# A change to a kernel

A Trainium2 kernel in Tile. Each change is traced through the code before it is run; then its result is given, and at the end why.

## The inputs

From the reference program:

~~~python
D_MODEL = 1024
BATCH = 1
SEQ = 1024
DEPTH = 1
SSM_D_INNER = D_MODEL
SSM_HEAD_DIM = 64
SSM_HEADS = SSM_D_INNER // SSM_HEAD_DIM
SSM_GROUPS = 4
SSM_D_STATE = 128
SSM_CONV = 4
SSM_CHUNK = 128
SSM_CONV_DIM = SSM_D_INNER + 2 * SSM_GROUPS * SSM_D_STATE
SB_HEAD_DIM = 128
SB_HEADS = 4
SB_QBLK = 128
NSA_HEAD_DIM = 64
NSA_Q_HEADS = 8
NSA_KV_HEADS = 2
CMP_STRIDE = 16
CMP_LEN = 2 * CMP_STRIDE
SEL_BLOCK = 64
N_SEL = 8
WINDOW = 512
NSA_QBLK = 32
D_FF = 11 * D_MODEL // 4
FFN_CONV = 3
NORM_EPS = 1e-6
NEG = -1e30
BIG = 1e30
IN_SPLIT_SIZES = (SSM_D_INNER, SSM_CONV_DIM, SSM_HEADS, 3 * SB_HEADS * SB_HEAD_DIM,
                  NSA_Q_HEADS * NSA_HEAD_DIM, 6 * NSA_KV_HEADS * NSA_HEAD_DIM, 3 * NSA_Q_HEADS, 3 * D_MODEL)
D_IN = sum(IN_SPLIT_SIZES)
kernel_name = "hybrid_ssd_stickbreak_nsa_block"
~~~

The reference program's inputs, by name, type and shape:

~~~text
x: float32 [1, 1024, 1024]
pre_mix_norm: float32 [1, 1024]
w_in: float32 [1, 1024, 9000]
ssm_conv_w: float32 [1, 4, 2048]
ssm_conv_b: float32 [1, 2048]
ssm_dt_bias: float32 [1, 16]
ssm_a_log: float32 [1, 16]
ssm_d: float32 [1, 16]
ssm_norm: float32 [1, 1024]
cmp_pos_k: float32 [1, 32, 64]
cmp_w1_k: float32 [1, 2048, 64]
cmp_w2_k: float32 [1, 64, 64]
cmp_pos_v: float32 [1, 32, 64]
cmp_w1_v: float32 [1, 2048, 64]
cmp_w2_v: float32 [1, 64, 64]
w_br_ssm: float32 [1, 1024, 1024]
w_br_sb: float32 [1, 512, 1024]
w_br_nsa: float32 [1, 512, 1024]
w_out: float32 [1, 1024, 1024]
post_mix_norm: float32 [1, 1024]
pre_ffn_norm: float32 [1, 1024]
ffn_w_up: float32 [1, 1024, 5632]
ffn_conv_w: float32 [1, 3, 5632]
ffn_conv_b: float32 [1, 5632]
ffn_w_down: float32 [1, 2816, 1024]
post_ffn_norm: float32 [1, 1024]
~~~

## The kernel

This version passes the check below. Parts that the changes do not touch are left out, as marked.

~~~python
import itertools
from contextlib import ExitStack
import numpy as np
import concourse.bass as bass
import concourse.tile as tile
from concourse import mybir
from concourse._compat import with_exitstack
F32 = mybir.dt.float32
R32 = mybir.dt.float32r
BF = mybir.dt.bfloat16
AF = mybir.ActivationFunctionType
OP = mybir.AluOpType
AX = mybir.AxisListType.X
PSUM = bass.MemoryType.PSUM
DRAM = bass.MemoryType.DRAM
T = 1024
DM = 1024
EPS = 1e-6
NEG = -1e30
NFF = 22
HEADS_G = 4
SB_SCALE = 128.0 ** -0.5
PV_PRE, PV_FFN, PV_SSM, PV_D, PV_CW, PV_CB, PV_FW, PV_FB, PV_PM, PV_PF = np.cumsum(
    [0, 8, 8, 8, 8, 64, 16, 132, 44, 8]).tolist()
PV_N = PV_PF + 8
C_ID, C_TI, C_MD, C_ME, C_TS, C_NT, C_NO = [128 * i for i in range(7)]
C_N = 7 * 128
def consts():
# ... lines 29 to 31 left out
    tab = np.concatenate([
# ... lines 33 to 38 left out
        -np.ones((128, 128), f),
    ], axis=1)
    slopes = (2.0 ** -np.arange(1, 9)).astype(f)
    t = np.arange(T)
    aug = np.zeros((2, 64, T), f)
# ... lines 44 to 50 left out
    tq = t.reshape(8, 128).T[:, :, None]
# ... lines 52 to 64 left out
    add = np.where(valid, np.where(forced, f(1e30), f(0)), f(NEG)).astype(f)
    fa = np.stack([fac, add], 1).reshape(8, 128, 32).transpose(1, 0, 2).reshape(128, 256)
    some = (p >= 31).astype(f)[:, None]
    return dict(c_tab=tab, c_aug=aug, c_qa=qa.reshape(128, 192), c_bias=np.ascontiguousarray(bias),
                c_fa=np.ascontiguousarray(fa), c_some=some)
def layout(a):
    def units(w, cols, width=128):
        w = w[:, cols]
        k = w.shape[0] // 128
        u = w.shape[1] // width
        return np.ascontiguousarray(
            w.reshape(k, 128, u, width).transpose(2, 1, 0, 3).reshape(u, 128, k * width))
    def per_channel(v):
        v = v.reshape(-1, v.shape[-1] // 128, 128) if v.ndim > 1 else v.reshape(1, -1, 128)
        return v.transpose(2, 1, 0).reshape(128, -1)
    g = {k: np.asarray(v) for k, v in a.items()}
    x = g.pop("x")[0]
    g = {k: v[0] for k, v in g.items()}
    w = g["w_in"]
    ar = np.arange
    XB, SB, NQ, NK, NG, MG, DT = 1024, 3088, 4624, 5136, 5904, 5928, 3072
    cols = [NK + ar(128), NK + 128 + ar(128)]
    for h in range(4):
        cols += [SB + 512 * s + 128 * h + ar(128) for s in range(3)]
    for q in range(4):
        cols += [XB + 256 * q + ar(256), XB + 1024 + 128 * q + ar(128), XB + 1536 + 128 * q + ar(128),
                 256 * q + ar(256)]
    cols += [MG + ar(3072)]
    wfm = units(w, np.concatenate(cols))
    tm = np.concatenate([NQ + ar(512), NK + 256 + ar(128), NK + 512 + ar(128), NK + 384 + ar(128),
                         NK + 640 + ar(128), DT + ar(16), NG + ar(24)])
    out = {}
    for i, (c0, c1) in enumerate(TM_CHUNKS):
        u = w[:, tm[c0:c1]].reshape(4, 2, 128, c1 - c0).transpose(0, 2, 1, 3)
        out[f"wtm{i}"] = np.ascontiguousarray(u.reshape(4, 128, 2 * (c1 - c0)))
    xorder = np.concatenate([np.r_[2 * q:2 * q + 2, 8 + q, 12 + q] for q in range(4)])
    ch = (xorder[:, None] * 128 + ar(128)).reshape(-1)
    forder = np.stack([ar(NFF), NFF + ar(NFF)], 1).reshape(-1)
    fch = (forder[:, None] * 128 + ar(128)).reshape(-1)
    pv = np.concatenate([
        per_channel(g["pre_mix_norm"]), per_channel(g["pre_ffn_norm"]), per_channel(g["ssm_norm"]),
        per_channel(np.repeat(g["ssm_d"], 64)), per_channel(g["ssm_conv_w"][:, ch]),
        per_channel(g["ssm_conv_b"][ch]), per_channel(g["ffn_conv_w"][:, fch]),
        per_channel(g["ffn_conv_b"][fch]), per_channel(g["post_mix_norm"]),
        per_channel(g["post_ffn_norm"])], axis=1)
# ... lines 110 to 116 stand in the diff
        pos=np.ascontiguousarray(np.tile(np.stack([g["cmp_pos_k"], g["cmp_pos_v"]]).transpose(2, 0, 1), (2, 1, 1))
                                 .reshape(128, 64)),
        w1=np.ascontiguousarray(np.stack([g["cmp_w1_k"], g["cmp_w1_v"]]).reshape(2, 32, 64, 64)
                                .transpose(0, 2, 1, 3)),
# ... lines 121 to 131 stand in the diff
NSA_LAG = 2
SB_FILL = 3
SSD_FILL = 2
SSD_LAST = 4
SSD_GATES = 4
@with_exitstack
def trunk(ctx: ExitStack, tc: tile.TileContext, A: dict, outT: bass.AP, dbg=None):
    nc = tc.nc
    act = nc.scalar.activation
    V, P = nc.vector, nc.gpsimd
    in_order = [False]
    def pe(f):
        def g(*a, **k):
            i = f(*a, **k)
            return tc.keep_in_program_order(i) if in_order[0] else i
        return g
    mm, tr = pe(nc.tensor.matmul), pe(nc.tensor.transpose)
    def fl(ap):
        return ap.bitcast(F32)
    cp = ctx.enter_context(tc.tile_pool(name="const", reuse_waits="tile", bufs=1))
    dram = ctx.enter_context(tc.tile_pool(name="scratch", reuse_waits="tile", bufs=1, space=DRAM))
    wp = ctx.enter_context(tc.tile_pool(name="w", reuse_waits="tile", bufs=1))
    TABLE = "natural_log_exp_and_others"
    nc.scalar.preload_act_table_set(TABLE)
    tab = cp.tile([128, C_N], F32, name="tab")
    pv = cp.tile([128, PV_N], F32, name="pv")
    ones = cp.tile([128, 128], F32, name="ones")
    V.memset(ones, 1.0)
    ident = tab[:, C_ID:C_ID + 128]
    tri_i = tab[:, C_TI:C_TI + 128]
    rtab = cp.tile([128, 384], R32, name="rtab")
    tri_s_r, neg_tri_r, neg_one_r = [rtab[:, 128 * i:128 * (i + 1)] for i in range(3)]
    def rsqrt_mean(r, v, ps, n):
        V.tensor_scalar(v, ps, 1.0 / n, EPS, op0=OP.mult, op1=OP.add)
        act(r, v, AF.Ln)
        act(r, r, AF.Exp, scale=-0.5)
        V.tensor_tensor(v, v, r, op=OP.mult)
        V.tensor_tensor(v, v, r, op=OP.mult)
        V.tensor_scalar(v, v, -0.5, 1.5, op0=OP.mult, op1=OP.add)
        V.tensor_tensor(r, r, v, op=OP.mult)
    def sigmoid(dst, src):
        act(dst, src, AF.Exp, scale=-1.0)
        act(dst, dst, AF.Ln, bias=1.0)
        act(dst, dst, AF.Exp, scale=-1.0)
    def pvc(base, i, n=1):
        return pv[:, base + i:base + i + n]
    scr = {}
    def scratch(name, shape):
        scr[name] = dram.tile(shape, F32, name=name, tag=name)
        return scr[name]
# ... lines 182 to 195 stand in the diff
        out = []
        for h in halves:
            ps = pool.tile([128, 512], F32, name="dense", tag="dense")
            for k in range(nk):
                s = slice(k * 128, (k + 1) * 128)
                for a, b in ((hi, 0), (hi, 1), (lo, 0)):
                    mm(ps, a[:, s], rhs(k, h)[b], start=k == 0 and a is hi and b == 0, stop=k == nk - 1 and a is lo)
            out.append(ps)
        return out
    def half_unit(pool, w, rhs, nk, h, out):
        ps = pool.tile([128, 512], F32, name="dense", tag="dense")
        out.append(ps)
        hi, lo = w
        for k in range(nk):
            s = slice(k * 128, (k + 1) * 128)
            for a, b in ((hi, 0), (hi, 1), (lo, 0)):
                mm(ps, a[:, s], rhs(k, h)[b], start=k == 0 and a is hi and b == 0, stop=k == nk - 1 and a is lo)
            yield
    def hs(h):
        return slice(h * 512, (h + 1) * 512)
    def conv(o, h, ps, taps, bias, halo):
        n = len(taps) - 1
        act(o[:, hs(h)], ps, AF.Identity, bias=bias, scale=taps[0])
        if h == 0:
            V.tensor_copy(halo[:, :n], ps[:, 512 - n:])
        for d in range(1, n + 1):
            V.scalar_tensor_tensor(o[:, h * 512 + d:(h + 1) * 512], ps[:, :512 - d], taps[d],
                                   o[:, h * 512 + d:(h + 1) * 512], op0=OP.mult, op1=OP.add)
            if h == 1:
                V.scalar_tensor_tensor(o[:, 512:512 + d], halo[:, n - d:n], taps[d], o[:, 512:512 + d],
                                       op0=OP.mult, op1=OP.add)
    st1 = ctx.enter_context(ExitStack())
    hp = st1.enter_context(tc.tile_pool(name="hT", reuse_waits="tile", bufs=1))
    h_hi = hp.tile([128, 8, T], R32, name="h_hi")
    h_lo = hp.tile([128, 8, T], R32, name="h_lo")
    psd = st1.enter_context(tc.tile_pool(name="psd", reuse_waits="tile", bufs=2, space=PSUM))
    psa = st1.enter_context(tc.tile_pool(name="psa", reuse_waits="tile", bufs=1, space=PSUM))
    def h_rhs(k, h):
        s = slice(h * 512, (h + 1) * 512)
# ... lines 235 to 248 left out
    start = ExitStack()
    tmw = start.enter_context(tc.tile_pool(name="tm_w", side="right", reuse_waits="tile", bufs=1))
    n1 = ExitStack()
    n1p = n1.enter_context(tc.tile_pool(name="n1", side="right", reuse_waits="tile", bufs=1))
    def load_x(h):
        xs = []
        for k in range(8):
            x = n1p.tile([128, 512], F32, name=f"x{k}", bufs=2)
            nc.sync.dma_start(x, A["xT"][k * 128:(k + 1) * 128, hs(h)])
            xs.append(x)
        return xs
    def norm(h, xs):
        ps = psd.tile([128, 512], F32, name="dense", tag="dense")
        for k in range(8):
            sq = n1p.tile([128, 512], F32, name="sq", bufs=2)
            act(sq, xs[k], AF.Square)
            mm(ps, ones, sq, start=k == 0, stop=k == 7)
        v = n1p.tile([128, 512], F32, name="v")
        r = n1p.tile([128, 512], F32, name="rstd", bufs=2)
        rsqrt_mean(r, v, ps, DM)
        for k in range(8):
            V.scalar_tensor_tensor(xs[k], xs[k], pvc(PV_PRE, k), r, op0=OP.mult, op1=OP.mult)
            act(h_hi[:, k, hs(h)], xs[k], AF.Copy)
            (P if k % 2 else V).tensor_tensor(h_lo[:, k, hs(h)], xs[k], fl(h_hi[:, k, hs(h)]), op=OP.subtract)
    def load_tm(ci):
        ws = []
        n = 2 * (TM_CHUNKS[ci][1] - TM_CHUNKS[ci][0])
        for p in range(4):
            raw = tmw.tile([128, 592], F32, name="traw", bufs=2)[:, :n]
            nc.sync.dma_start(raw, A[f"wtm{ci}"][p])
            hi = tmw.tile([128, 592], R32, name="thi", bufs=4)[:, :n]
            lo = tmw.tile([128, 592], R32, name="tlo", bufs=4)[:, :n]
            act(hi, raw, AF.Copy)
            P.tensor_tensor(lo, raw, fl(hi), op=OP.subtract)
            ws.append((hi, lo))
        return ws
    xs = load_x(0)
    nc.sync.dma_start(pv, A["pv"])
    tm0 = load_tm(0)
    xs = xs, load_x(1)
    norm(0, xs[0])
    nc.sync.dma_start(tab, A["c_tab"])
    norm(1, xs[1])
    n1.close()
    V.tensor_copy(rtab, tab[:, C_TS:C_TS + 384])
    U_CMP, U_SB, U_SSM, U_GATE = 0, 2, 14, 38
    def unit_steps(u, evict):
        w = load_w(A["wfm"][u], 1024)
        for h in range(2):
            ps, = fm_unit(psd, w, h_rhs, 8, halves=(h,))
            evict(h, ps)
            yield
    def fine_steps(u, evict):
        w = load_w(A["wfm"][u], 1024)
        for h in range(2):
            out = []
            yield from half_unit(psd, w, h_rhs, 8, h, out)
            evict(h, out[0])
    class Fill:
        def __init__(self, *gens):
            self.g = itertools.chain(*gens)
        def take(self, n):
            for _ in itertools.islice(self.g, n):
                pass
        def rest(self):
            for _ in self.g:
                pass
    gp = st1.enter_context(tc.tile_pool(name="gp", reuse_waits="tile", bufs=2))
    def gates(j0, j1, steps=unit_steps):
        for j in range(j0, j1):
            def evict(h, ps):
                e = gp.tile([128, 512], F32, name="gate_e")
                sigmoid(e, ps)
                nc.sync.dma_start(g_d[j * 128:(j + 1) * 128, hs(h)], e)
            yield from steps(U_GATE + j, evict)
    keep = st1.enter_context(tc.tile_pool(name="keep", reuse_waits="tile", bufs=1))
    dt_t = keep.tile([128, 8, 16], F32, name="dt_t")
    dta_hi = keep.tile([128, 8, 16], R32, name="dta_hi")
    dta_lo = keep.tile([128, 8, 16], R32, name="dta_lo")
# ... lines 328 to 330 left out
    nsa = ExitStack()
    nsa_stage(nc, tc, nsa, locals(), start)
    nsa.close()
    sb = ExitStack()
    sb_stage(nc, tc, sb, locals())
    sb.close()
    ssd = ExitStack()
    ssd_stage(nc, tc, ssd, locals())
    ssd.close()
    st1.close()
    st2 = ExitStack()
    tail_stage(nc, tc, st2, locals())
    st2.close()
# ... lines 344 to 346 left out
def nsa_stage(nc, tc, es, env, start):
    E = L(env)
    A, act, V, P, mm, tr, fl = E.A, E.act, E.V, E.P, E.mm, E.tr, E.fl
    ident, ps_s, ps_t, ps_o, ps_b, ps_tb = E.ident, E.ps_s, E.ps_t, E.ps_o, E.ps_b, E.ps_tb
    kp = es.enter_context(tc.tile_pool(name="nsa_k", reuse_waits="tile", bufs=1))
# ... lines 352 to 357 left out
    nc.sync.dma_start(qa.rearrange("p a b c -> p (a b c)"), A["c_qa"])
    fa = kp.tile([128, 8, 2, 16], F32, name="fa")
    nc.sync.dma_start(fa.rearrange("p a b c -> p (a b c)"), A["c_fa"])
    some = kp.tile([128, 1], F32, name="some")
    nc.sync.dma_start(some, A["c_some"])
# ... lines 363 to 368 left out
    P.memset(V1, 1.0)
    early = ExitStack()
    wk = early.enter_context(tc.tile_pool(name="nsa_w", side="right", reuse_waits="tile", bufs=1))
    ks_ = ExitStack()
    kt = ks_.enter_context(tc.tile_pool(name="nsa_kt", side="right", reuse_waits="tile", bufs=1))
    ktm = kt.tile([128, 8, 256], F32, name="ktm")
    dtr = wk.tile([128, 8, 40], F32, name="dtr")
    def token_major(ci, ws):
        n = TM_CHUNKS[ci][1] - TM_CHUNKS[ci][0]
        for t in range(8):
            ps = (ps_s, ps_t)[t % 2]() if ci == 0 else ps_s()
            for k in range(8):
                hi, lo = ws[k // 2]
                s = slice((k % 2) * n, (k % 2 + 1) * n)
                ts = slice(t * 128, (t + 1) * 128)
                for a, b in ((E.h_hi, hi), (E.h_hi, lo), (E.h_lo, hi)):
                    mm(ps[:, :n], a[:, k, ts], b[:, s], start=(k == 0 and a is E.h_hi and b is hi),
                       stop=(k == 7 and a is E.h_lo))
            if ci < 2:
                act(qtm[:, t, ci * 256:(ci + 1) * 256], ps[:, :256], AF.Copy, scale=0.125)
            elif ci == 2:
# ... lines 390 to 395 left out
    ck_ = ExitStack()
    ck = ck_.enter_context(tc.tile_pool(name="cmp", reuse_waits="tile", bufs=1))
    pos = ck.tile([128, 2, 32], F32, name="pos")
    nc.sync.dma_start(pos.rearrange("p a l -> p (a l)"), A["pos"])
    for s in range(2):
        w1 = ck.tile([128, 32, 128], F32, name="w1", bufs=1)
        P.memset(w1, 0.0)
        w2 = ck.tile([128, 2, 128], F32, name="w2", bufs=2)
        P.memset(w2, 0.0)
        for g in range(2):
            nc.sync.dma_start(w1[g * 64:(g + 1) * 64, :, g * 64:(g + 1) * 64], A["w1"][s])
# ... lines 407 to 416 left out
        for _ in E.unit_steps(E.U_CMP + s, evict):
# ... lines 418 to 448 left out
    kg = es.enter_context(tc.tile_pool(name="nsa_kg", reuse_waits="tile", bufs=1))
# ... lines 450 to 482 left out
    act(da, da, AF.Exp, scale=-1.0)
    act(da, da, AF.Ln, bias=1.0)
    V.scalar_tensor_tensor(E.dt_t, dz, 0.0, da, op0=OP.max, op1=OP.add)
# ... lines 486 to 490 left out
    V.tensor_tensor(E.dta_lo, dta, fl(E.dta_hi), op=OP.subtract)
    early.close()
    start.close()
    wk = es.enter_context(tc.tile_pool(name="nsa_q", reuse_waits="tile", bufs=2))
    def compressed(g, i):
# ... lines 496 to 502 left out
        ps = pq[:, 256:]
# ... lines 504 to 509 left out
        V.tensor_tensor(pf, ps, bias, op=OP.add)
# ... lines 511 to 537 left out
        for _ in range(3):
# ... lines 539 to 554 left out
        p1 = ps_b()
# ... lines 556 to 569 left out
    def maxima(g, i):
# ... lines 571 to 576 left out
        for h in range(4):
            for a in range(2):
                lo, hi = k0s[a] * 128, (i + 1) * 128
                parts = [(lo, hi)] if hi - lo <= 512 else [(lo, lo + (hi - lo) // 256 * 128),
                                                          (lo + (hi - lo) // 256 * 128, hi)]
                for n, (c0, c1) in enumerate(parts):
# ... lines 583 to 585 left out
                    last = c1 == hi
# ... lines 587 to 597 left out
        V.tensor_reduce(m, mx, axis=AX, op=OP.max)
# ... lines 599 to 609 left out
    def attend():
        run = []
        def score(g, i, a, kb):
            Q1, Q2, _ = res[g, i]
# ... lines 614 to 626 left out
        def value(w, g, i, a, kb):
            k0 = max(0, i - 4) if a else 0
# ... lines 629 to 641 left out
            f = wk.tile([128, 4], F32, name="of")
# ... lines 643 to 659 left out
        while True:
# ... lines 661 to 663 left out
            wait.append(b and (score(*b), *b))
# ... lines 665 to 674 left out
    E.in_order[0] = True
# ... lines 676 to 684 left out
        slots = max(NSA_SLOTS, len(blocks)) if n < 16 else NSA_LAG + 6
# ... lines 686 to 692 left out
        for _ in itertools.chain(ga, gb):
# ... lines 694 to 696 left out
        ps = ps_b()
        mm(ps[:, :128], lhs, df, start=True, stop=True)
        act(dst.rearrange("p c h -> p (c h)"), ps[:, :128], AF.Exp)
    E.in_order[0] = False
    fill.rest()
def sb_stage(nc, tc, es, env):
    E = L(env)
    A, act, V, P, mm, tr, fl = E.A, E.act, E.V, E.P, E.mm, E.tr, E.fl
    ident, ps_s, ps_t, ps_o, ps_b = E.ident, E.ps_s, E.ps_t, E.ps_o, E.ps_b
    hd = es.enter_context(tc.tile_pool(name="sb_h", reuse_waits="tile", bufs=2))
    wk = es.enter_context(tc.tile_pool(name="sb_w", reuse_waits="tile", bufs=2))
    def project(h, res):
# ... lines 709 to 711 left out
        k_lo = hd.tile([128, T], R32, name="k_lo")
        v = hd.tile([128, 8, 128], F32, name="v")
        res.extend((q_hi, q_lo, k_hi, k_lo, v))
        def ev_q(c, ps):
            s = E.hs(c)
            act(q_hi[:, s], ps, AF.Copy, scale=SB_SCALE)
            V.scalar_tensor_tensor(q_lo[:, s], ps, SB_SCALE, fl(q_hi[:, s]), op0=OP.mult, op1=OP.subtract)
        def ev_k(c, ps):
            s = E.hs(c)
            act(k_hi[:, s], ps, AF.Copy)
            V.tensor_tensor(k_lo[:, s], ps, fl(k_hi[:, s]), op=OP.subtract)
        def ev_v(c, ps):
            vT = hd.tile([128, 512], F32, name="vT")
            act(vT, ps, AF.Copy)
            pt = E.psd.tile([128, 512], F32, name="dense", tag="dense")
            for j in range(4):
                s = slice(j * 128, (j + 1) * 128)
                tr(pt[:, s], vT[:, s], ident)
            V.tensor_copy(v[:, c * 4:(c + 1) * 4, :].rearrange("p a b -> p (a b)"), pt)
        for n, ev in enumerate((ev_q, ev_k, ev_v)):
            yield from E.unit_steps(E.U_SB + 3 * h + n, ev)
    def chain(h, c, ps_z, ps_out, q_hi, q_lo, k_hi, k_lo, v):
        def tl(nm, dt=F32, bufs=None):
            return wk.tile([128, 512], dt, name=nm, tag=f"{nm}{c}", bufs=bufs)
# ... lines 736 to 739 left out
        for kb in range(top, -1, -1):
            j = kb - 4 * c
            c0 = min(max(j, 0) * 128, 256)
            qs = slice(c * 512 + c0, (c + 1) * 512)
            ks = slice(kb * 128, (kb + 1) * 128)
            dg = slice(c0, (j + 1) * 128)
            def strict(x):
                if j >= 0:
                    P.affine_select(x[:, dg], x[:, dg], pattern=[[1, (j + 1) * 128 - c0]], compare_op=OP.is_ge,
                                    fill=0.0, base=c0 - 128 * j - 1, channel_multiplier=-1)
            pz = ps_z()
            mm(pz[:, c0:], k_hi[:, ks], q_hi[:, qs], start=True, stop=False)
            mm(pz[:, c0:], k_hi[:, ks], q_lo[:, qs], start=False, stop=False)
            mm(pz[:, c0:], k_lo[:, ks], q_hi[:, qs], start=False, stop=True)
            a = tl("sa")
            V.tensor_scalar(a[:, c0:], pz[:, c0:], 60.0, None, op0=OP.min)
            act(a[:, c0:], a[:, c0:], AF.Exp)
            act(a[:, c0:], a[:, c0:], AF.Ln, bias=1.0)
            V.tensor_tensor(a[:, c0:], pz[:, c0:], a[:, c0:], op=OP.max)
            strict(a)
            s_hi = tl("s_hi", R32)
            s_lo = tl("s_lo", R32)
            act(s_hi[:, c0:], a[:, c0:], AF.Copy)
            V.tensor_tensor(s_lo[:, c0:], a[:, c0:], fl(s_hi[:, c0:]), op=OP.subtract)
            terms = [(E.neg_tri_r, s_lo), (E.neg_tri_r, s_hi)] + [(E.neg_one_r, r) for r in (Rs or ())[::-1]]
            for n, (l, r) in enumerate(terms):
                mm(pz[:, c0:], l, r[:, c0:], start=False, stop=n == len(terms) - 1, skip_group_check=True)
            if kb > 0:
                if kb == top:
                    P.memset(R[:, :c0], 0.0)
                    P.tensor_copy(R[:, c0:], a[:, c0:])
                else:
                    P.tensor_tensor(R[:, c0:], R[:, c0:], a[:, c0:], op=OP.add)
                Rs = (tl("r_hi", R32), tl("r_lo", R32))
                act(Rs[0], R, AF.Copy)
                V.tensor_tensor(Rs[1], R, fl(Rs[0]), op=OP.subtract)
            yield
            act(a[:, c0:], pz[:, c0:], AF.Exp)
            strict(a)
            mm(po[:, c0:], v[:, kb, :], a[:, c0:], start=kb == top, stop=kb == 0, skip_group_check=True)
            yield
        y = wk.tile([128, 512], F32, name="ysb", bufs=2)
        act(y, po, AF.Copy)
        nc.sync.dma_start(E.y_d[(8 + h) * 128:(9 + h) * 128, c * 512:(c + 1) * 512], y)
    def attend(h, fill, *qkv):
        gens = [chain(h, 1, ps_s, ps_o, *qkv), chain(h, 0, ps_t, ps_b, *qkv)]
        n = m = 0
        while gens:
            for x in list(gens):
                if len(gens) == 2 and x is gens[1] and n % 2:
                    continue
# ... lines 791 to 796 left out
    st = [[] for _ in range(4)]
    E.Fill(project(0, st[0])).rest()
    g0, g1 = N_GATES
    cut = [g0 + (g1 - g0) * n // 4 for n in range(5)]
    for h in range(4):
        more = [project(h + 1, st[h + 1])] if h < 3 else []
        fill = E.Fill(*more, E.gates(cut[h], cut[h + 1]))
        attend(h, fill, *st[h])
        fill.rest()
def ssd_stage(nc, tc, es, env):
    E = L(env)
    A, act, V, P, mm, tr, fl = E.A, E.act, E.V, E.P, E.mm, E.tr, E.fl
    ident, ps_s, ps_t, ps_o, ps_b, pvc = E.ident, E.ps_s, E.ps_t, E.ps_o, E.ps_b, E.pvc
    gi = es.enter_context(tc.tile_pool(name="ssd_g", reuse_waits="tile", bufs=2))
    wk = es.enter_context(tc.tile_pool(name="ssd_w", reuse_waits="tile", bufs=2))
    tri_i = E.tri_i
    last = [None]
    def silu(dst, src, tmp):
        E.sigmoid(tmp, src)
        V.tensor_tensor(dst, src, tmp, op=OP.mult)
    def project(q, res):
        for u in range(6):
            o = gi.tile([128, T], F32, name=f"ssm{u}")
            res.append(o)
            if u < 4:
                cu = q * 4 + u
                halo = wk.tile([128, 4], F32, name="halo")
            def evict(h, ps):
                x = o[:, E.hs(h)]
                if u < 4:
                    E.conv(o, h, ps, [pvc(PV_CW, 4 * cu + 3 - d) for d in range(4)], pvc(PV_CB, cu), halo)
# ... lines 828 to 830 left out
    def scan(q, fill, x0, x1, B, C, z0, z1):
        xs, zs = (x0, x1), (z0, z1)
        state = wk.tile([128, 4, 64], F32, name="state", bufs=1)
        sf = state.rearrange("p h d -> p (h d)")
        hs = slice(4 * q, 4 * q + 4)
        tb = tri_i[:, None, :].to_broadcast([128, 4, 128])
        def front(c):
            cs = slice(c * 128, (c + 1) * 128)
            pseg = ps_s()
            for n, d in enumerate((E.dta_hi, E.dta_lo)):
                r = wk.tile([128, 4, 128], R32, name=f"R{n}")
                P.tensor_tensor(r, tb, fl(d[:, c, hs])[:, :, None].to_broadcast([128, 4, 128]), op=OP.mult)
                mm(pseg, E.tri_s_r, r.rearrange("p h t -> p (h t)"), start=n == 0, stop=n == 1)
# ... lines 844 to 846 left out
            for n in range(2):
                tr(pt[:, n * 128:(n + 1) * 128], xs[n][:, cs], ident)
            tr(pt[:, 256:384], B[:, cs], ident)
            mm(pt[:, 384:512], B[:, cs], C[:, cs], start=True, stop=True)
            xdt = wk.tile([128, 4, 64], F32, name="xdt")
            V.tensor_tensor(xdt, pt[:, :256].rearrange("p (h d) -> p h d", h=4),
                            E.dt_t[:, c, hs, None].to_broadcast([128, 4, 64]), op=OP.mult)
            cb = wk.tile([128, 128], F32, name="cb")
            V.tensor_tensor(cb, pt[:, 384:512], tri_i, op=OP.mult)
            W = wk.tile([128, 4, 128], F32, name="W")
            P.tensor_tensor(W, dec, cb[:, None, :].to_broadcast([128, 4, 128]), op=OP.mult)
            Bt = xe = None
            if c < 7:
                Bt = wk.tile([128, 128], F32, name="Bt")
                act(Bt, pt[:, 256:384], AF.Copy)
                xe = wk.tile([128, 4, 64], F32, name="xe")
                V.tensor_tensor(xe, xdt, dec[:, :, 127:128].to_broadcast([128, 4, 64]), op=OP.mult)
            return c, cs, xdt, W, Bt, xe
        def back(c, cs, xdt, W, Bt, xe):
            pb = ps_b()
            if c > 0:
                mm(pb[:, :256], C[:, cs], sf, start=True, stop=True)
                yi = wk.tile([128, 4, 64], F32, name="yi")
                V.tensor_tensor(yi, pb[:, :256].rearrange("p (h d) -> p h d", h=4),
                                E.eac[:, c, hs, None].to_broadcast([128, 4, 64]), op=OP.mult)
            if c < 7:
                pst = pb[:, 256:512]
                mm(pst, Bt, xe.rearrange("p h d -> p (h d)"), start=True, stop=True)
                if c == 0:
                    V.tensor_copy(sf, pst)
                else:
                    V.tensor_tensor(state, state, E.eend[:, c, hs, None].to_broadcast([128, 4, 64]), op=OP.mult)
                    V.tensor_tensor(sf, sf, pst, op=OP.add)
            po = ps_o()
            for h in range(4):
                o = po[(h % 2) * 64:(h % 2 + 1) * 64, (h // 2) * 128:(h // 2 + 1) * 128]
                mm(o, xdt[:, h, :], W[:, h, :], start=h < 2, stop=c == 0, skip_group_check=True)
            if c > 0:
                yf = yi.rearrange("p h d -> p (h d)")
                for n in range(2):
                    ns = slice(n * 128, (n + 1) * 128)
                    last[0] = mm(po[:, ns], yf[:, ns], ident, start=False, stop=True, skip_group_check=True)
            for n in range(2):
                V.scalar_tensor_tensor(xs[n][:, cs], xs[n][:, cs], pvc(PV_D, 2 * q + n), po[:, n * 128:(n + 1) * 128],
                                       op0=OP.mult, op1=OP.add)
        st = front(0)
        for c in range(8):
            new = front(c + 1) if c < 7 else None
            back(*st)
            fill.take(SSD_FILL if q < 3 else c < SSD_LAST)
            st = new
        for n in range(2):
            V.tensor_tensor(xs[n], xs[n], zs[n], op=OP.mult)
            act(zs[n], xs[n], AF.Square)
        P.tensor_tensor(z0, z0, z1, op=OP.add)
        for h in range(2):
            s = slice(h * 512, (h + 1) * 512)
            ps = ps_s()
            mm(ps, E.ones, z0[:, s], start=True, stop=True)
            E.rsqrt_mean(z1[:, s], z0[:, s], ps, 256)
        for n in range(2):
            V.scalar_tensor_tensor(xs[n], xs[n], pvc(PV_SSM, 2 * q + n), z1, op0=OP.mult, op1=OP.mult)
            r0 = (2 * q + n) * 128
            nc.sync.dma_start(E.y_d[r0:r0 + 128, :], xs[n])
    st = [[] for _ in range(4)]
    E.Fill(project(0, st[0])).rest()
    g1 = N_GATES[1]
    cut = [g1 + (24 - SSD_GATES - g1) * n // 3 for n in range(4)] + [24]
    for q in range(4):
        more = [project(q + 1, st[q + 1])] if q < 3 else []
        fill = E.Fill(*more, E.gates(cut[q], cut[q + 1]))
        scan(q, fill, *st[q])
        with tc.issue_after(last[0].ins):
            fill.rest()
def tail_stage(nc, tc, es, env):
    E = L(env)
    A, act, V, P, mm, tr, fl, pvc = E.A, E.act, E.V, E.P, E.mm, E.tr, E.fl, E.pvc
    load_w, fm_unit = E.load_w, E.fm_unit
# ... lines 925 to 935 stand in the diff
    bt = br.enter_context(tc.tile_pool(name="br", reuse_waits="tile", bufs=2))
    def load_y(k):
        raw = bt.tile([128, T], F32, name="yraw")
        nc.sync.dma_start(raw, E.y_d[k * 128:(k + 1) * 128, :])
        hi = yp.tile([128, T], R32, name="yhi")
        lo = yp.tile([128, T], R32, name="ylo")
        act(hi, raw, AF.Copy)
        V.tensor_tensor(lo, raw, fl(hi), op=OP.subtract)
        return hi, lo
    part = {}
    for n, (br_i, k0, nk, src) in enumerate(((2, 12, 4, "wb_nsa"), (1, 8, 4, "wb_sb"), (0, 0, 8, "wb_ssm"))):
        ys = [load_y(k0 + k) for k in range(nk)]
        for j in range(8):
            pss = fm_unit(psd, load_w(A[src][j], nk * 128), lambda k, h: [y[:, hs(h)] for y in ys[k]], nk)
            e = bt.tile([128, T], F32, name="ge")
            nc.sync.dma_start(e, E.g_d[(br_i * 8 + j) * 128:(br_i * 8 + j + 1) * 128, :])
            for h in range(2):
                b = e[:, hs(h)]
                d = b
                if n == 0:
                    d = part[h, j] = lo_t(F32)
                V.tensor_tensor(d, pss[h], b, op=OP.mult)
                if n == 1:
                    P.tensor_tensor(part[h, j], part[h, j], b, op=OP.add)
                elif n == 2:
                    P.tensor_tensor(b, part[h, j], b, op=OP.add)
                    hi, lo = mix[h, j] = hi_t(), lo_t()
# ... lines 963 to 1109 stand in the diff
    arrays = layout(inputs)
    arrays.update(consts())
    nc = bacc.Bacc("TRN2", target_bir_lowering=False, num_devices=1)
# ... lines 1113 to 1119 stand in the diff
~~~

## The check

Each version is built for the chip and then run in the instruction-level simulator with its race detector on. The run must end, and the outputs must be finite and agree with the reference within bounds. A version can fail by a data race, a semaphore race, a deadlock, NaN or inf, wrong values, a read of memory that it has not written, or a refusal by the build. The simulator fills memory that was never written with NaN and refuses most reads of bytes that still belong to an earlier tile. Tile gives a tile its slot at its first write; tiles of one tag take their slots in the order in which the code first writes them, while other ready work may be reordered; a deadlock over slots is found when the kernel is built.

## Change 1, to the kernel above

~~~diff
--- before.py
+++ after.py
@@ -110,7 +110,6 @@
     assert pv.shape == (128, PV_N)
     up = g["ffn_w_up"]
     dn = g["ffn_w_down"]
-    dns = [units(dn[c * 128:(c + n) * 128], ar(DM)) for c, n in DOWN]
     out.update(
         xT=np.ascontiguousarray(x.T), wfm=wfm, pv=np.ascontiguousarray(pv),
         hv=np.ascontiguousarray(np.stack([g["ssm_dt_bias"], g["ssm_a_log"]])),
@@ -121,11 +120,10 @@
         w2=np.ascontiguousarray(np.stack([g["cmp_w2_k"], g["cmp_w2_v"]])),
         wb_ssm=units(g["w_br_ssm"], ar(DM)), wb_sb=units(g["w_br_sb"], ar(DM)),
         wb_nsa=units(g["w_br_nsa"], ar(DM)), wo=units(g["w_out"], ar(DM)),
-        wup=units(up, fch), **{f"wdn{i}": d for i, d in enumerate(dns)})
+        wup=units(up, fch), wdn=units(dn, ar(DM)))
     return out
 TM_CHUNKS = [(0, 256), (256, 512), (512, 768), (768, 1064)]
-DOWN = [(0, 4), (4, 4), (8, 4), (12, 4), (16, 2), (18, 4)]
-LAST = [(0, 512), (512, 768), (768, 1024)]
+DOWN = [(0, 8), (8, 8), (16, 6)]
 N_GATES = (9, 14)
 NSA_FILL = (2, 0)
 NSA_SLOTS = 9
@@ -182,14 +180,19 @@
     y_d = scratch("y_d", [16 * 128, T])
     g_d = scratch("g_d", [24 * 128, T])
     x1_d = scratch("x1_d", [DM, T])
+    m_d = scratch("m_d", [NFF * 128, T])
     if dbg is not None:
         dbg.update(scr)
-    def load_w(src, n, tiles=None):
+    def load_raw(src, n=1024):
         raw = wp.tile([128, n], F32, name="wraw", bufs=2)
         nc.sync.dma_start(raw, src)
-        hi, lo = tiles or (wp.tile([128, n], R32, name="whi", bufs=2), wp.tile([128, n], R32, name="wlo", bufs=2))
+        return raw
+    def load_w(src, n):
+        return split_w(load_raw(src, n), n)
+    def split_w(raw, n):
+        hi, lo = wp.tile([128, n], R32, name="whi", bufs=2), wp.tile([128, n], R32, name="wlo", bufs=2)
         act(hi, raw, AF.Copy)
-        (V if tiles else P).tensor_tensor(lo, raw, fl(hi), op=OP.subtract)
+        P.tensor_tensor(lo, raw, fl(hi), op=OP.subtract)
         return hi, lo
     def fm_unit(pool, w, rhs, nk, halves=(0, 1)):
         hi, lo = w
@@ -925,11 +928,11 @@
     psd = es.enter_context(tc.tile_pool(name="psd2", reuse_waits="tile", bufs=6, space=PSUM))
     psn = es.enter_context(tc.tile_pool(name="psn", reuse_waits="tile", bufs=2, space=PSUM))
     mp = es.enter_context(tc.tile_pool(name="mixed", reuse_waits="tile", bufs=1))
-    def hi_t(dt=R32):
-        return mp.tile([128, 512], dt, name="hi", bufs=16)
+    def hi_t():
+        return mp.tile([128, 512], R32, name="hi", bufs=16)
     def lo_t(dt=R32):
         return mp.tile([128, 512], dt, name="lo", bufs=17)
-    mix, h2 = {}, {}
+    mix = {}
     hs = E.hs
     br = ExitStack()
     yp = br.enter_context(tc.tile_pool(name="y", reuse_waits="tile", bufs=9))
@@ -963,147 +966,230 @@
                     act(hi, b, AF.Copy)
                     V.tensor_tensor(lo, b, fl(hi), op=OP.subtract)
     br.close()
+    mp2 = es.enter_context(tc.tile_pool(name="mixed2", reuse_waits="tile", bufs=1))
+    def hi2_t(dt=R32):
+        return mp2.tile([128, 512], dt, name="hi2", bufs=12)
+    def lo2_t(dt=R32):
+        return mp2.tile([128, 512], dt, name="lo2", bufs=12)
+    fo = ExitStack()
+    hp = fo.enter_context(tc.tile_pool(name="hidden", side="right", reuse_waits="tile", bufs=2))
     op = ExitStack()
     ow = op.enter_context(tc.tile_pool(name="ow", reuse_waits="tile", bufs=2))
-    for h in range(2):
-        o = ow.tile([128, 8, 512], F32, name="o")
-        ss = ow.tile([128, 512], F32, name="oss")
+    ops = {}
+    outs = []
+    def add_split(hi, lo, src, cs, eng):
+        act(hi[:, cs], src, AF.Copy)
+        eng.tensor_tensor(lo[:, cs], src, fl(hi[:, cs]), op=OP.subtract)
+    for h, c0, c1 in ((0, 0, 512), (1, 0, 256), (1, 256, 512)):
+        cs = slice(c0, c1)
+        W = c1 - c0
+        ts = slice(h * 512 + c0, h * 512 + c1)
+        if c0 == 0:
+            o = ow.tile([128, 8, 512], F32, name="o")
+            outs.append(o)
+            xs = []
+            for j in range(8):
+                x = (lo2_t if h else hi2_t)(F32)
+                nc.sync.dma_start(x, A["xT"][j * 128:(j + 1) * 128, hs(h)])
+                xs.append(x)
+        ss = ow.tile([128, 512], F32, name="oss", bufs=1)
         def sumsq(j, src):
             if j == 0:
-                act(ss, src, AF.Square)
+                act(ss[:, :W], src, AF.Square)
             else:
                 sq = ow.tile([128, 512], F32, name="osq")
-                act(sq, src, AF.Square)
-                V.tensor_tensor(ss, ss, sq, op=OP.add)
+                act(sq[:, :W], src, AF.Square)
+                V.tensor_tensor(ss[:, :W], ss[:, :W], sq[:, :W], op=OP.add)
         def rstd():
             ps = psn.tile([128, 512], F32, name="psn", tag="psn")
-            mm(ps, E.ones, ss, start=True, stop=True)
+            mm(ps[:, :W], E.ones, ss[:, :W], start=True, stop=True)
             r = ow.tile([128, 512], F32, name="orstd")
-            E.rsqrt_mean(r, ss, ps, DM)
-            return r
+            E.rsqrt_mean(r[:, :W], ss[:, :W], ps[:, :W], DM)
+            return r[:, :W]
         for j in range(8):
-            ps, = fm_unit(psd, load_w(A["wo"][j], 1024), lambda k, _: mix[h, k], 8, halves=(h,))
-            act(o[:, j, :], ps, AF.Copy)
+            hi, lo = load_w(A["wo"][j], 1024)
+            ps = psd.tile([128, 512], F32, name="dense", tag="dense")[:, :W]
+            for k in range(8):
+                s = slice(k * 128, (k + 1) * 128)
+                for n, (a, b) in enumerate(((hi, 0), (hi, 1), (lo, 0))):
+                    mm(ps, a[:, s], mix[h, k][b][:, cs], start=k == 0 and n == 0, stop=k == 7 and n == 2)
+            act(o[:, j, cs], ps, AF.Copy)
             sumsq(j, ps)
         r = rstd()
         for j in range(8):
-            x = ow.tile([128, 512], F32, name="ox", bufs=8)
-            nc.sync.dma_start(x, A["xT"][j * 128:(j + 1) * 128, hs(h)])
-            V.scalar_tensor_tensor(o[:, j, :], o[:, j, :], pvc(PV_PM, j), r, op0=OP.mult, op1=OP.mult)
-            V.tensor_tensor(o[:, j, :], o[:, j, :], x, op=OP.add)
-            sumsq(j, o[:, j, :])
-            nc.sync.dma_start(E.x1_d[j * 128:(j + 1) * 128, hs(h)], o[:, j, :])
+            V.scalar_tensor_tensor(o[:, j, cs], o[:, j, cs], pvc(PV_PM, j), r, op0=OP.mult, op1=OP.mult)
+            V.tensor_tensor(o[:, j, cs], o[:, j, cs], xs[j][:, cs], op=OP.add)
+            sumsq(j, o[:, j, cs])
+            nc.sync.dma_start(E.x1_d[j * 128:(j + 1) * 128, ts], o[:, j, cs])
         r = rstd()
-        for j in range(9):
-            if j < 8:
-                i = V.scalar_tensor_tensor(o[:, j, :], o[:, j, :], pvc(PV_FFN, j), r, op0=OP.mult, op1=OP.mult)
-                tc.keep_in_program_order(i)
-                hi, lo = h2[h, j] = hi_t(), lo_t()
-                act(hi, o[:, j, :], AF.Copy)
-            if j > 0:
-                hi, lo = h2[h, j - 1]
-                if j % 2:
-                    P.tensor_tensor(lo, o[:, j - 1, :], fl(hi), op=OP.subtract)
-                else:
-                    tc.keep_in_program_order(V.tensor_tensor(lo, o[:, j - 1, :], fl(hi), op=OP.subtract))
+        def scaled(j):
+            V.scalar_tensor_tensor(o[:, j, cs], o[:, j, cs], pvc(PV_FFN, j), r, op0=OP.mult, op1=OP.mult)
+            return o[:, j, cs]
+        if h == 0:
+            ops["B11"], ops["B21"] = [[(hi_t(), lo_t()) for _ in range(4)] for _ in range(2)]
+            for j in range(8):
+                add_split(*ops["B11" if j < 4 else "B21"][j % 4], scaled(j), cs, P if j % 2 else V)
+            continue
+        if c0 == 0:
+            for nm in ("T2", "T3", "T1"):
+                ops[nm] = [(hi2_t(), lo2_t()) for _ in range(4)]
+            for nm in ("B22", "T4"):
+                ops[nm] = [(hi_t(), lo_t()) for _ in range(4)]
+        o0 = outs[0]
+        for j in range(4):
+            b12, b22 = scaled(j), scaled(j + 4)
+            b11, b21 = o0[:, j, cs], o0[:, j + 4, cs]
+            V.tensor_tensor(b11, b12, b11, op=OP.subtract)
+            P.tensor_tensor(b12, b22, b12, op=OP.subtract)
+            t2 = ow.tile([128, 512], F32, name="osq")[:, :W]
+            V.tensor_tensor(t2, b22, b11, op=OP.subtract)
+            V.tensor_tensor(b21, b21, t2, op=OP.subtract)
+            for nm, src, eng in (("T2", t2, P), ("T3", b12, P), ("T1", b11, V), ("T4", b21, V), ("B22", b22, P)):
+                add_split(*ops[nm][j], src, cs, eng)
     op.close()
-    fw = es.enter_context(tc.tile_pool(name="ffn", reuse_waits="tile", bufs=1))
-    acc = fw.tile([128, 8, T], F32, name="acc")
-    def h2_rhs(k, h):
-        return h2[h, k]
-    def up_tiles():
-        return [(fw.tile([128, T], F32, name=f"u{s}", bufs=2), fw.tile([128, 4], F32, name="halo", bufs=4))
-                for s in range(2)]
-    def up(f, tiles, halves=(0, 1)):
-        for s, (o, halo) in enumerate(tiles):
-            u = 2 * f + s
-            w = load_w(A["wup"][u], 1024)
-            for h in halves:
-                ps, = fm_unit(psd, w, h2_rhs, 8, halves=(h,))
-                E.conv(o, h, ps, [pvc(PV_FW, 3 * u + 2 - d) for d in range(3)], pvc(PV_FB, u), halo)
-            if s == 0 and halves[-1] == 1:
-                act(o, o, AF.Gelu_apprx_tanh)
-        if halves[-1] == 0:
-            return
-        a, b = tiles[0][0], tiles[1][0]
+    fw = fo.enter_context(tc.tile_pool(name="ffn", reuse_waits="tile", bufs=1))
+    def bank():
+        return psd.tile([128, 512], F32, name="dense", tag="dense")
+    def product(ps, w, nm, start=True):
+        hi, lo = w
+        for k in range(4):
+            s = slice(k * 128, (k + 1) * 128)
+            for n, (a, b) in enumerate(((hi, 0), (hi, 1), (lo, 0))):
+                mm(ps, a[:, s], ops[nm][k][b], start=start and k == 0 and n == 0, stop=k == 3 and n == 2,
+                   skip_group_check=True)
+    def half_w(w, n):
+        return [x[:, n * 512:(n + 1) * 512] for x in w]
+    def split_s(nm, src, eng):
+        hi = fw.tile([128, 512], R32, name=nm + "h")
+        lo = fw.tile([128, 512], R32, name=nm + "l")
+        act(hi, src, AF.Copy)
+        eng.tensor_tensor(lo, src, fl(hi), op=OP.subtract)
+        return hi, lo
+    def convolve(f, s, h, ps, st):
+        u = 2 * f + s
+        E.conv(st[s], h, ps, [pvc(PV_FW, 3 * u + 2 - d) for d in range(3)], pvc(PV_FB, u), st[2 + s])
+    def hidden():
+        return [hp.tile([128, T], F32, name=n) for n in ("ha", "hb")] + \
+               [hp.tile([128, 4], F32, name=n) for n in ("halo_a", "halo_b")]
+    def first(f):
+        st = hidden()
+        c1 = hp.tile([128, 512], F32, name="c1")
+        g = load_w(A["wup"][2 * f], 1024)
+        p = bank()
+        product(p, half_w(g, 0), "B11")
+        act(c1, p, AF.Copy)
+        product(p, half_w(g, 1), "B21", start=False)
+        convolve(f, 0, 0, p, st)
+        u = load_w(A["wup"][2 * f + 1], 1024)
+        p = bank()
+        product(p, half_w(u, 0), "B11")
+        product(p, half_w(u, 1), "B21", start=False)
+        convolve(f, 1, 0, p, st)
+        return st, c1
+    def up(f, begun=None):
+        rg, ru = [E.load_raw(A["wup"][2 * f + s]) for s in range(2)]
+        a11, a12, a21, a22 = rg[:, :512], rg[:, 512:], ru[:, :512], ru[:, 512:]
+        if begun:
+            st, c1 = begun
+        else:
+            st, c1 = hidden(), hp.tile([128, 512], F32, name="c1")
+            g = E.split_w(rg, 1024)
+        s1, s2, s3, s4 = [fw.tile([128, 512], F32, name=f"s{n}") for n in range(4)]
+        P.tensor_tensor(s1, a21, a22, op=OP.add)
+        P.tensor_tensor(s2, s1, a11, op=OP.subtract)
+        S2 = split_s("S2", s2, P)
+        P.tensor_tensor(s3, a11, a21, op=OP.subtract)
+        S3 = split_s("S3", s3, P)
+        S1 = split_s("S1", s1, P)
+        if not begun:
+            A22 = split_s("A22", a22, P)
+        P.tensor_tensor(s4, a12, s2, op=OP.subtract)
+        S4 = split_s("S4", s4, P)
+        if not begun:
+            p1 = bank()
+            product(p1, half_w(g, 0), "B11")
+            act(c1, p1, AF.Copy)
+        p6 = bank()
+        product(p6, S2, "T2")
+        u2 = fw.tile([128, 512], F32, name="u2", bufs=2)
+        V.tensor_tensor(u2, p6, c1, op=OP.add)
+        p7 = bank()
+        product(p7, S3, "T3")
+        u3 = fw.tile([128, 512], F32, name="u3")
+        V.tensor_tensor(u3, p7, u2, op=OP.add)
+        if not begun:
+            product(p1, half_w(g, 1), "B21", start=False)
+            convolve(f, 0, 0, p1, st)
+        p5 = bank()
+        product(p5, S1, "T1")
+        V.tensor_tensor(u3, p5, u3, op=OP.add)
+        if not begun:
+            product(p7, A22, "T4", start=False)
+            c21 = fw.tile([128, 512], F32, name="c21")
+            V.tensor_tensor(c21, p7, u2, op=OP.add)
+            convolve(f, 1, 0, c21, st)
+        convolve(f, 1, 1, u3, st)
+        product(p5, S4, "B22", start=False)
+        V.tensor_tensor(u2, p5, u2, op=OP.add)
+        convolve(f, 0, 1, u2, st)
+        a, b = st[:2]
+        act(a, a, AF.Gelu_apprx_tanh)
         V.tensor_tensor(a, a, b, op=OP.mult)
-        hi = fw.tile([128, T], R32, name="mhi", bufs=6)
-        lo = fw.tile([128, T], R32, name="mlo", bufs=6)
-        act(hi, a, AF.Copy)
-        V.tensor_tensor(lo, a, fl(hi), op=OP.subtract)
-        ms.append((hi, lo))
-    def down(ci, ms, also=None):
-        nf = DOWN[ci][1]
+        nc.sync.dma_start(E.m_d[f * 128:(f + 1) * 128, :], a)
+    begun = [first(f) for f in range(2)]
+    for f in range(NFF):
+        up(f, begun[f] if f < 2 else None)
+    fo.close()
+    tc.keep_in_program_order(nc.scalar.preload_act_table_set(E.TABLE))
+    dw = es.enter_context(tc.tile_pool(name="down", reuse_waits="tile", bufs=1))
+    SLOTS = [0] * 4 + [1] * 4 + [0] * 4 + [1] * 8 + [0] * 8
+    def load_m(h):
+        ms = []
+        for k in range(NFF):
+            raw = dw.tile([128, 512], F32, name="mraw", bufs=3)
+            nc.sync.dma_start(raw, E.m_d[k * 128:(k + 1) * 128, hs(h)])
+            two = SLOTS[(h * NFF + k) % 28]
+            hi, lo = (hi2_t(), lo2_t()) if two else (hi_t(), lo_t())
+            act(hi, raw, AF.Copy)
+            (V if k % 2 else P).tensor_tensor(lo, raw, fl(hi), op=OP.subtract)
+            ms.append((hi, lo))
+        return ms
+    def end(acc, x1, ss, h, pieces):
+        for c0, c1 in pieces:
+            W = c1 - c0
+            cs = slice(c0, c1)
+            ps = psn.tile([128, 512], F32, name="psn", tag="psn")
+            mm(ps[:, :W], E.ones, ss[:, cs], start=True, stop=True)
+            r = dw.tile([128, 512], F32, name="frstd", bufs=2)
+            E.rsqrt_mean(r[:, :W], ss[:, cs], ps[:, :W], DM)
+            for j in range(8):
+                V.tensor_tensor(acc[j][:, cs], acc[j][:, cs], r[:, :W], op=OP.mult)
+                (V if j % 2 and h else P).tensor_tensor(acc[j][:, cs], acc[j][:, cs], x1[j][:, cs], op=OP.add)
+                nc.sync.dma_start(E.outT[j * 128:(j + 1) * 128, h * 512 + c0:h * 512 + c1], acc[j][:, cs])
+    for h in range(2):
+        ms = load_m(h)
+        acc, x1 = [], []
+        ss = dw.tile([128, 512], F32, name="fss", bufs=2)
         for j in range(8):
-            pss = fm_unit(psd, load_w(A[f"wdn{ci}"][j], nf * 128), lambda k, h: [m[:, hs(h)] for m in ms[k]], nf)
-            for h, ps in enumerate(pss):
-                if ci == 0:
-                    act(acc[:, j, hs(h)], ps, AF.Copy)
-                else:
-                    V.tensor_tensor(acc[:, j, hs(h)], acc[:, j, hs(h)], ps, op=OP.add)
-            if also:
-                also(j)
-    todo = None
-    last = len(DOWN) - 1
-    first = [up_tiles() for _ in range(2)]
-    for f, tiles in enumerate(first):
-        up(f, tiles, (0,))
-    for ci, (f0, nf) in enumerate(DOWN):
-        ms = []
-        for f in range(f0, f0 + nf):
-            if f < len(first):
-                up(f, first[f], (1,))
+            x1.append(dw.tile([128, 512], F32, name="fx1", bufs=8))
+            nc.sync.dma_start(x1[j], E.x1_d[j * 128:(j + 1) * 128, hs(h)])
+            ps = bank()
+            for k0, n in DOWN:
+                hi, lo = load_w(A["wdn"][j][:, k0 * 128:(k0 + n) * 128], n * 128)
+                for k in range(n):
+                    s = slice(k * 128, (k + 1) * 128)
+                    for m, (a, b) in enumerate(((hi, 0), (hi, 1), (lo, 0))):
+                        mm(ps, a[:, s], ms[k0 + k][b], start=k0 + k == 0 and m == 0,
+                           stop=k0 + k == NFF - 1 and m == 2)
+            acc.append(dw.tile([128, 512], F32, name="acc", bufs=12))
+            if j == 0:
+                act(ss, ps, AF.Square)
             else:
-                up(f, up_tiles())
-        if ci < last - 1:
-            down(ci, ms)
-        elif ci < last:
-            todo = ms
-    tc.keep_in_program_order(nc.scalar.preload_act_table_set(E.TABLE))
-    ws, x1s = [], []
-    down(last - 1, todo, lambda j: ws.append(load_w(A[f"wdn{last}"][j], 512, (hi_t(), lo_t()))))
-    for j in range(8):
-        x1s.append((hi_t(F32), lo_t(F32)))
-        for h in range(2):
-            nc.sync.dma_start(x1s[j][h], E.x1_d[j * 128:(j + 1) * 128, hs(h)])
-    nf = DOWN[last][1]
-    ended = None
-    def start_norm(s, ss):
-        W = s.stop - s.start
-        ps = psn.tile([128, 512], F32, name="psn", tag="psn")
-        mm(ps[:, :W], E.ones, ss[:, :W], start=True, stop=True)
-        r = fw.tile([128, T], F32, name="u1", bufs=2)
-        E.rsqrt_mean(r[:, :W], ss[:, :W], ps[:, :W], DM)
-        for j in range(8):
-            V.tensor_tensor(acc[:, j, s], acc[:, j, s], r[:, :W], op=OP.mult)
-            h = s.start // 512
-            x1 = x1s[j][h][:, s.start - h * 512:s.stop - h * 512]
-            (V if s.stop == T and j % 2 else P).tensor_tensor(x1, x1, acc[:, j, s], op=OP.add)
-            nc.sync.dma_start(E.outT[j * 128:(j + 1) * 128, s], x1)
-    for s0, s1 in LAST:
-        s = slice(s0, s1)
-        W = s1 - s0
-        ss = fw.tile([128, T], F32, name="u0", bufs=2)
-        for j in range(8):
-            ps = psd.tile([128, 512], F32, name="dense", tag="dense")
-            hi, lo = ws[j]
-            for k in range(nf):
-                for n, (a, b) in enumerate(((hi, 0), (hi, 1), (lo, 0))):
-                    mm(ps[:, :W], a[:, k * 128:(k + 1) * 128], ms[k][b][:, s], start=k == 0 and n == 0,
-                       stop=k == nf - 1 and n == 2)
-            V.tensor_tensor(acc[:, j, s], acc[:, j, s], ps[:, :W], op=OP.add)
-            if j == 0:
-                act(ss[:, :W], acc[:, j, s], AF.Square)
-            else:
-                sq = fw.tile([128, 512], F32, name="fsq", bufs=2)
-                act(sq[:, :W], acc[:, j, s], AF.Square)
-                V.tensor_tensor(ss[:, :W], ss[:, :W], sq[:, :W], op=OP.add)
-            act(acc[:, j, s], acc[:, j, s], AF.Copy, scale=pvc(PV_PF, j))
-            if j == 3 and ended:
-                start_norm(*ended)
-                ended = None
-        ended = s, ss
-    start_norm(*ended)
+                sq = dw.tile([128, 512], F32, name="fsq", bufs=2)
+                act(sq, ps, AF.Square)
+                V.tensor_tensor(ss, ss, sq, op=OP.add)
+            act(acc[j], ps, AF.Copy, scale=pvc(PV_PF, j))
+        end(acc, x1, ss, h, [(0, 256), (256, 512)] if h else [(0, 512)])
 def kernel(**inputs):
     import concourse.bacc as bacc
     from concourse.bass_utils import run_bass_kernel_spmd
@@ -1113,7 +1199,7 @@
     A = {k: nc.dram_tensor("in_" + k, v.shape, mybir.dt.from_np(v.dtype), kind="ExternalInput").ap()
          for k, v in arrays.items()}
     outT = nc.dram_tensor("out_0_dram", (DM, T), F32, kind="ExternalOutput").ap()
-    with tile.TileContext(nc, schedule_with_timeline_sim=True) as tc:
+    with tile.TileContext(nc) as tc:
         trunk(tc, A, outT)
     r = run_bass_kernel_spmd(nc, [{"in_" + k: v for k, v in arrays.items()}], core_ids=[0])
     return np.ascontiguousarray(r.results[0]["out_0_dram"].T)[None]
~~~

### Trace

1. Hunks in order.
- layout: `wdn` becomes one array `units(dn, ar(DM))`, shape [8,128,2816].
- `DOWN` = (0,8),(8,8),(16,6); `LAST` removed.
- DRAM scratch `m_d`; `load_w` split into `load_raw` and `split_w` (tags wraw, whi, wlo, 2 slots each).
- `hi_t` loses its dtype argument; `h2` removed.
- Tail: pools mixed2 (hi2 12, lo2 12), hidden (right side, bufs 2), ow; output projection in three column pieces; Winograd operands `ops`; `first`/`up` with PSUM tag dense (6 banks); pool down with `SLOTS`.
- `TileContext` loses `schedule_with_timeline_sim`.

2. Weight slices. `A["wdn"][j][:, k0*128:(k0+n)*128]` covers 0:1024, 1024:2048, 2048:2816; inside bounds. `start` at k=0, m=0 and `stop` at k=21, m=2 give one group per bank.

3. Algebra. A11/A12 are the gate weight halves, A21/A22 the up weight halves; B columns are the token halves.
- S1=a21+a22, S2=S1−a11, S3=a11−a21, S4=a12−S2.
- T1=b12−b11 (into b11), T3=b22−b12 (into b12, after b11 read it), t2=b22−T1, T4'=b21−t2=−T4.
- u2=P1+P6, u3=u2+P7, then u3+P5=C22. c21=(P7+A22·T4')+u2=U3−P4=C21. C12=(P5+P3)+u2. C11=P1+P2.
The identities hold. S tiles live in [feature, channel] layout, and the sums are elementwise, so the layout is consistent.

4. Aliasing of B11/B21. `add_split` copies o0 into `ops` tiles at h=0, before h=1 overwrites `b11`, `b21` in o0; tracked as write after read. The `x1_d` store of o0 precedes `scaled`. Closed.

5. Slots hi (16) and lo (17). After the branches: 16 mix hi, 16 mix lo, one lo spare. At the end of piece (0,0,512) the 8 mix[0] pairs are dead; B11/B21 take 8 hi, 8 lo. In piece (1,0,256), B22 and T4 are first written: 8 more hi tiles. Live then: B11/B21 (8) and mix[1] (8), which piece (1,256,512) still reads through `mix[h, k][b][:, cs]`. No hi slot is free, so `act(hi[:, cs], ...)` for T4[0] waits for mix[1]'s last matmul, in piece 3, j=7.

6. Can piece 3's matmuls finish without that write? They need whi (ScalarE copy), wlo (GpSimd), and psd banks evacuated by `act(o[:, j, cs], ps)` and `sumsq`. Ready work may be reordered, so here it takes same-tag order, full tags and data dependencies to close a cycle. Eight groups use six banks, so at least j=0,1 must be evacuated, including `sumsq`.

7. The `sumsq` chain in piece 3. j=0 writes a new `ss` (oss, 1 slot); piece 2's `ss` was last used in its second `rstd`, which is free of the stall. j=1 writes `sq`, tag osq, 2 slots, after all of piece 2's osq tiles, among them the four `t2 = ow.tile(..., name="osq")`.

8. Can the four t2 tiles be written and released? t2[j] is read by `b21 = b21 − t2` and by `add_split` for T2 (hi2/lo2). The b21 write needs only earlier readers of o0 and t2. So release depends on T2[j]'s hi2 and lo2 slots, not directly on T4.

9. hi2 (12 slots). h=0 x tiles: 8, dead after piece 1. Then T2,T3,T1 for j=0..3: 12 tiles; all get slots.

10. lo2 (12 slots). h=1 x tiles: `x = (lo2_t if h else hi2_t)(F32)`, 8 tiles, loaded at `c0 == 0` and read again in piece 3 by `xs[j][:, cs]`. Four slots remain. First-write order: j=0 T2lo, T3lo, T1lo; j=1 T2lo. That is four: 12 of 12 taken. The T tiles live through every `up`. Next in order: j=1 T3lo, T1lo, then j=2 T2lo; each waits for an x tile to be released.

11. Release of x[j]: `V.tensor_tensor(o[:, j, cs], o[:, j, cs], xs[j][:, cs], op=OP.add)` in piece 3, after the `scalar_tensor_tensor` with `r`, which is piece 3's first `rstd()`, which reads `ss` after `sumsq(1..7)`.

12. osq slots by hand. Piece 2's sq tiles are dead. t2[0] takes slot A, is read by T2[0] hi and lo, released. t2[1] takes B, T2[1]lo has the fourth slot, released. t2[2] takes A, t2[3] takes B. `eng.tensor_tensor(lo[:, cs], src, ...)` for T2[2] and T2[3] cannot get a lo2 slot, so both osq slots stay held. Piece 3's `sq` for j=1 follows t2[3] in tag order and has no slot.

13. The cycle: sq(piece 3, j=1) needs an osq slot ← release of t2[2] ← T2[2]lo write ← lo2 slot ← release of x[0] ← add in piece 3 ← `r` ← `ss` ← sq(piece 3, j=1). Could another order escape it? Tiles of one tag are first written in code order, so sq cannot pass t2[2] and t2[3], and T2[2]lo cannot pass T3[1]lo. Count check: 8 x + 12 T = 20 lo2 tiles, 12 slots. The tags are the names "lo2" and "osq"; the passing code relies on the same naming by sharing `name="lo"` between F32 `part` and R32 tiles under 17 slots (16 parts plus one). The cycle holds on every schedule.

14. Space, which the build could refuse as well. Tail, KiB per partition: const about 3.5+1.2+0.5+1.5=6.7; w 24; mixed 66; mixed2 48; sum 144.7. hidden: ha, hb 16, c1 4, halos small: about 20.2. ow: o 32, oss 2, osq 4, orstd 4 = 42. Total about 206.9, within 5 KiB of the roughly 208 KiB that the Trainium skill, "SBUF — State Buffer", gives as usable. In bytes: tab 3584, pv 308×4=1232, ones 512, rtab 1536 = 6864; w 24576; mixed 67584; mixed2 49152; hidden 16384+4096+64=20544; ow 43008. Sum 211728 against about 208 KiB: 1264 spare if that is taken as 212992, before padding; any const tiles in omitted lines are unseen. It fits on the printed lines.

15. ffn phase: 144.7+20.1, plus s0–s3 8, S1–S4 and A22 20, u2 4, u3 2, c21 2 = 36: 200.8. down: mraw 6, frstd 4, fss 4, fx1 16, acc 24, fsq 4 = 58 on 144.7: 202.7. Both fit.

16. PSUM reads in mid-group: `act(c1, p)` then `product(..., start=False)`. The Trainium skill, "PSUM — Partial Sum Buffer", allows a synchronised read of a partial sum; bits stay set, so the later matmuls add. Each VectorE op has one PSUM input; GpSimd touches SBUF only.

17. `SLOTS` for h=0: hi 4+4 then two: indices 0–3, 8–11, 20–21 give 10 hi; 4–7, 12–19 give 12 hi2; within 16 and 12. h=1: indices 22–27, then 0–15: 6+4+4=14 hi, 8 hi2, reusing h=0's tiles once dead. No cycle there.

18. Forecast. The slot cycle of steps 10–13 is certain and is found at build, ahead of anything simulated. The space total is tight but fits by 1264 bytes. The expected failure is a deadlock over lo2 and osq slots.

Verdict before the run: it deadlocks (chance of passing: 7 in 100).

### Result

The version deadlocked.

~~~text
DeadlockException: Deadlock detected!
Tile hi_13675 (needed by I-13696, InstActivation from kernel.py::981) is waiting for a slot of tag 'hi' (without tag= or offset=, a tile's tag is its name) of pool 'mixed' (bufs=16); all of that tag's slots are held by hi_12374, hi_12444, hi_12514, hi_12584, hi_12654, hi_12724, hi_12794, hi_12864, hi_13241, hi_13243, hi_13245, hi_13247, hi_13249, hi_13251, hi_13253, hi_13255.
Tile dense_14001 (needed by I-14002, InstMatmult from kernel.py::143) is waiting for a slot of tag 'dense' (without tag= or offset=, a tile's tag is its name) of pool 'psd2' (bufs=6); all of that tag's slots are held by dense_13791, dense_13826, dense_13861, dense_13896, dense_13931, dense_13966.
Tile lo2_13654 (needed by I-13710, InstTensorTensor from kernel.py::982) is waiting for a slot of tag 'lo2' (without tag= or offset=, a tile's tag is its name) of pool 'mixed2' (bufs=12); all of that tag's slots are held by lo2_13282, lo2_13284, lo2_13286, lo2_13288, lo2_13290, lo2_13292, lo2_13294, lo2_13296, lo2_13644, lo2_13646, lo2_13652, lo2_13660.
Tile whi_14211 (needed by I-14213, InstActivation from kernel.py::194) is waiting for a slot of tag 'whi' (without tag= or offset=, a tile's tag is its name) of pool 'w' (bufs=2); all of that tag's slots are held by whi_13997, whi_14175.
Tile wraw_14285 (needed by I-14286, InstDMACopy from kernel.py::188) is waiting for a slot of tag 'wraw' (without tag= or offset=, a tile's tag is its name) of pool 'w' (bufs=2); all of that tag's slots are held by wraw_14209, wraw_14249.
Tile osq_13817 (needed by I-13818, InstActivation from kernel.py::1001) is waiting for a slot of tag 'osq' (without tag= or offset=, a tile's tag is its name) of pool 'ow' (bufs=2); all of that tag's slots are held by osq_13721, osq_13738.
If the tiles on a line above must be live at the same time, raise bufs= for their tag or give some of them another tag.
  line 1202, in kernel: with tile.TileContext(nc) as tc:
~~~

## Trying a fix

Steps 10 to 13 found it: `lo2_13654`, T3[1]'s low half, finds its 12 slots held by eight h=1 x tiles and four T tiles, while `osq_13721` and `osq_13738` (t2[2], t2[3]) block `osq_13817`. A repair must keep piece 3's x tiles out of `lo2`; streaming them costs no space.

~~~diff
--- before.py
+++ after.py
@@ -989,6 +989,6 @@
             outs.append(o)
             xs = []
-            for j in range(8):
-                x = (lo2_t if h else hi2_t)(F32)
+            for j in range(0 if h else 8):
+                x = hi2_t(F32)
                 nc.sync.dma_start(x, A["xT"][j * 128:(j + 1) * 128, hs(h)])
                 xs.append(x)
@@ -1019,5 +1019,10 @@
         for j in range(8):
             V.scalar_tensor_tensor(o[:, j, cs], o[:, j, cs], pvc(PV_PM, j), r, op0=OP.mult, op1=OP.mult)
-            V.tensor_tensor(o[:, j, cs], o[:, j, cs], xs[j][:, cs], op=OP.add)
+            if h == 0:
+                x = xs[j]
+            else:
+                x = ow.tile([128, 512], F32, name="osq")[:, :W]
+                nc.sync.dma_start(x, A["xT"][j * 128:(j + 1) * 128, ts])
+            V.tensor_tensor(o[:, j, cs], o[:, j, cs], x, op=OP.add)
             sumsq(j, o[:, j, cs])
             nc.sync.dma_start(E.x1_d[j * 128:(j + 1) * 128, ts], o[:, j, cs])
~~~

The 12 `lo2` slots now serve exactly the 12 T tiles, so every t2 is released without piece 3. Each streamed x takes an `osq` slot and frees it at its add, which needs only `sq` tiles written earlier. The late `hi` tiles of T4 and B22 wait for mix[1] but hold nothing its matmuls need. No pool grows. The remaining risks are the tight 1264 bytes and a fault in the later feed-forward or down phases that the deadlock hid. Chance of passing: 84 in 100.

The patched version passed the check.

The pass confirms the cycle and cures it for the check; the patched version was not run on a chip. For token half 1 it gives up loading all eight `x` ahead: they now share two `osq` slots with `sq` and `t2`. "must keep piece 3's x tiles out of `lo2`" is too strong: a tag of its own for `t2`, one slot paid for by `orstd` with `bufs=1`, is another place by the printed code. "1264 bytes" should be about 1,100.

## Why change 1 failed

Without `tag=` or `offset=` a tile's tag is its name, and tiles of one tag are first written in code order, as the check states; so tiles that cannot be released bar every later tile of their tag once they fill its slots. In the kernel before the change `osq` held only `sq`, freed by the addition into `ss` that follows it, and `x` had eight slots of its own tag `ox`.

On a chip. The build stops while the instructions are being ordered, so no program exists and nothing reaches a chip.

The trace in hindsight. Steps 10 to 13 decided it, and step 5 named the wait on `hi`, which is not the knot. The space count of step 14 is off by 16 bytes: `PV_N` is 296 + 8 = 304, not 308, so `pv` takes 1216 bytes, the sum is 211712 and, against about 212,800, about 1,100 bytes are spare, not the 1264 of steps 14 and 18. The conclusion that the printed lines fit stands.

Step 14 could not see the left-out lines; the patched version, whose pool `ow` takes the same 43008 bytes, was built and passed. Steps 3 and 17 agree with that pass. No second fault showed.

To carry over. When a change gives a new tile an existing name in a Tile pool, follow its last reader: if that reader waits for a slot of another full tag, check that no later tile of the shared tag lies on the path that frees that slot.
